# Late SWDGE loading of gate weights and gains, ordered gate products, and TensorE transposes for the last head group's value corners

A Trainium2 kernel in Tile, reviewed for correctness before it was run.

## The reference

~~~python
import jax, jax.numpy as jnp
from jax import lax
import numpy as np
D_MODEL = 2048
BATCH = 1
SEQ = 256
DEPTH = 2
N_HEADS = 16
HEAD_DIM = D_MODEL // N_HEADS
D_FF = 4 * D_MODEL
N_META = 16
BLOCK = 128
N_A_LAYERS = DEPTH // 2
N_B_LAYERS = DEPTH - N_A_LAYERS
RMS_EPS = 1e-6
FGATE_BIAS_LO = 1.0
FGATE_BIAS_HI = 6.0
kernel_name = "yoco_fox_stickbreak_hybrid"
def rms_norm(x, g):
    xf = x.astype(jnp.float32)
    y = xf * lax.rsqrt(jnp.mean(xf * xf, axis=-1, keepdims=True) + RMS_EPS)
    return (y * g.astype(jnp.float32)).astype(x.dtype)
def split_heads(t):
    b, l, _ = t.shape
    return t.reshape(b, l, N_HEADS, HEAD_DIM)
def query_blocks(total_len):
    bounds = [(0, N_META)]
    for start in range(N_META, total_len, BLOCK):
        bounds.append((start, min(start + BLOCK, total_len)))
    return bounds
def forgetting_attention(q, k, v, cum_logf):
    scale = HEAD_DIM ** -0.5
    outs = []
    for qs, qe in query_blocks(q.shape[1]):
        s = jnp.einsum('bqhd,bkhd->bhqk', q[:, qs:qe], k[:, :qe]).astype(jnp.float32) * scale
        s = s + cum_logf[:, :, qs:qe, None] - cum_logf[:, :, None, :qe]
        q_pos = jnp.arange(qs, qe)
        k_pos = jnp.arange(qe)
        mask = k_pos[None, :] <= q_pos[:, None]
        s = jnp.where(mask, s, -jnp.inf)
        p = jax.nn.softmax(s, axis=-1).astype(v.dtype)
        outs.append(jnp.einsum('bhqk,bkhd->bqhd', p, v[:, :qe]))
    return jnp.concatenate(outs, axis=1)
def stick_breaking_attention(q, k, v):
    scale = HEAD_DIM ** -0.5
    outs = []
    for qs, qe in query_blocks(q.shape[1]):
        z = jnp.einsum('bqhd,bkhd->bhqk', q[:, qs:qe], k[:, :qe]).astype(jnp.float32) * scale
        q_pos = jnp.arange(qs, qe)
        k_pos = jnp.arange(qe)
        mask = k_pos[None, :] < q_pos[:, None]
        log_beta = jax.nn.log_sigmoid(z)
        log_one_minus = jnp.where(mask, jax.nn.log_sigmoid(-z), 0.0)
        suffix = lax.cumsum(log_one_minus, axis=3, reverse=True) - log_one_minus
        a = jnp.where(mask, jnp.exp(log_beta + suffix), 0.0).astype(v.dtype)
        outs.append(jnp.einsum('bhqk,bkhd->bqhd', a, v[:, :qe]))
    return jnp.concatenate(outs, axis=1)
def squared_relu_mlp(h, w_up, w_down):
    u = h @ w_up
    return jnp.square(jax.nn.relu(u)) @ w_down
def setup_inputs(seed: int = 0) -> dict:
    key = jax.random.key(seed)
    ks = jax.random.split(key, 16)
    f32 = jnp.float32
    d_in_scale = D_MODEL ** -0.5
    x = jax.random.normal(ks[0], (BATCH, SEQ, D_MODEL), f32)
    meta_tokens = jax.random.normal(ks[1], (N_META, D_MODEL), f32)
    norm_attn = 1.0 + 0.02 * jax.random.normal(ks[2], (DEPTH, D_MODEL), f32)
    norm_mlp = 1.0 + 0.02 * jax.random.normal(ks[3], (DEPTH, D_MODEL), f32)
    w_up = jax.random.normal(ks[4], (DEPTH, D_MODEL, D_FF), f32) * d_in_scale
    w_down = jax.random.normal(ks[5], (DEPTH, D_FF, D_MODEL), f32) * (D_FF ** -0.5)
    fox_w_in = jax.random.normal(ks[6], (N_A_LAYERS, D_MODEL, 3 * D_MODEL + N_HEADS), f32) * d_in_scale
    fox_b_f = (jnp.linspace(FGATE_BIAS_LO, FGATE_BIAS_HI, N_HEADS, dtype=f32)[None, :]
               + 0.1 * jax.random.normal(ks[7], (N_A_LAYERS, N_HEADS), f32))
    fox_w_o = jax.random.normal(ks[8], (N_A_LAYERS, D_MODEL, D_MODEL), f32) * d_in_scale
    kv_norm = 1.0 + 0.02 * jax.random.normal(ks[9], (D_MODEL,), f32)
    w_kv = jax.random.normal(ks[10], (D_MODEL, 2 * D_MODEL), f32) * d_in_scale
    sb_w_q = jax.random.normal(ks[11], (N_B_LAYERS, D_MODEL, D_MODEL), f32) * d_in_scale
    sb_w_o = jax.random.normal(ks[12], (N_B_LAYERS, D_MODEL, D_MODEL), f32) * d_in_scale
    final_norm = 1.0 + 0.02 * jax.random.normal(ks[13], (D_MODEL,), f32)
    return {"x": x, "meta_tokens": meta_tokens, "norm_attn": norm_attn, "norm_mlp": norm_mlp,
            "w_up": w_up, "w_down": w_down, "fox_w_in": fox_w_in, "fox_b_f": fox_b_f,
            "fox_w_o": fox_w_o, "kv_norm": kv_norm, "w_kv": w_kv, "sb_w_q": sb_w_q,
            "sb_w_o": sb_w_o, "final_norm": final_norm}
def reference(x, meta_tokens, norm_attn, norm_mlp, w_up, w_down, fox_w_in, fox_b_f, fox_w_o,
              kv_norm, w_kv, sb_w_q, sb_w_o, final_norm):
    b = x.shape[0]
    meta = jnp.broadcast_to(meta_tokens[None].astype(x.dtype), (b, N_META, D_MODEL))
    h = jnp.concatenate([meta, x], axis=1)
    length = h.shape[1]
    shared_k = None
    shared_v = None
    for layer in range(DEPTH):
        a = rms_norm(h, norm_attn[layer])
        if layer < N_A_LAYERS:
            i = layer
            proj = a @ fox_w_in[i]
            q, k, v, f_logit = jnp.split(proj, [D_MODEL, 2 * D_MODEL, 3 * D_MODEL], axis=-1)
            logf = jax.nn.log_sigmoid(f_logit.astype(jnp.float32) + fox_b_f[i].astype(jnp.float32))
            cum_logf = jnp.cumsum(logf, axis=1).transpose(0, 2, 1)
            o = forgetting_attention(split_heads(q), split_heads(k), split_heads(v), cum_logf)
            h = h + o.reshape(b, length, D_MODEL) @ fox_w_o[i]
        else:
            if layer == N_A_LAYERS:
                c = rms_norm(h, kv_norm)
                k_s, v_s = jnp.split(c @ w_kv, 2, axis=-1)
                shared_k = split_heads(k_s)
                shared_v = split_heads(v_s)
            i = layer - N_A_LAYERS
            q = split_heads(a @ sb_w_q[i])
            o = stick_breaking_attention(q, shared_k, shared_v)
            h = h + o.reshape(b, length, D_MODEL) @ sb_w_o[i]
        h = h + squared_relu_mlp(rms_norm(h, norm_mlp[layer]), w_up[layer], w_down[layer])
    return rms_norm(h, final_norm)[:, N_META:]
_drawn_inputs = setup_inputs
def setup_inputs(seed=0):
    import zlib
    import numpy as np
    out = dict(_drawn_inputs(seed))
    spreads = {}
    factors = {'norm_attn': 4.969, 'kv_norm': 6.2, 'final_norm': 7.708, 'norm_mlp': 3.262}
    for name, (base, spread) in spreads.items():
        noise = np.random.default_rng([zlib.crc32(name.encode()), seed]).standard_normal(out[name].shape)
        drawn = base * np.exp(spread * noise) if base else spread * noise
        out[name] = __import__('jax').numpy.asarray(drawn.astype(out[name].dtype))
    for name, factor in factors.items():
        out[name] = (out[name] * factor).astype(out[name].dtype)
    return out
~~~

## The kernel before

This version passed the check below.

~~~python
import math
from contextlib import ExitStack
import concourse.bass as bass
import concourse.tile as tile
from concourse import mybir
from concourse._compat import with_exitstack
from concourse.masks import make_identity
F32 = mybir.dt.float32
F32R = mybir.dt.float32r
AF = mybir.ActivationFunctionType
ALU = mybir.AluOpType
AX = mybir.AxisListType
P = 128
D = 2048
NC = D // P
M = 16
S = 256
T = M + S
EPS = 1e-6
BIG = 1.0e30
QSCALE = 1.0 / math.sqrt(P)
N_FF = 4
ROWS = {0: (48, 368), M: (0, 320)}
SPAN = 6
XROW = 640
G_M0, G_KV, G_A1, G_M1, G_FIN = range(5)
G_A0 = None
@with_exitstack
def yoco_kernel(ctx: ExitStack, tc: tile.TileContext, hT_in, gains, b_f, w_f, w_qkv0, w_o0, w_up, w_dn,
                w_kv, w_q1, w_o1, outT):
    nc = tc.nc
    const = ctx.enter_context(tc.tile_pool(name="const", bufs=1))
    wraw = ctx.enter_context(tc.tile_pool(name="wraw", bufs=4))
    align = ctx.enter_context(tc.tile_pool(name="align", bufs=1))
    wspl = ctx.enter_context(tc.tile_pool(name="wspl", bufs=4))
    xs = ctx.enter_context(tc.tile_pool(name="xs", bufs=2))
    tmp = ctx.enter_context(tc.tile_pool(name="tmp", bufs=2))
    att = ctx.enter_context(tc.tile_pool(name="att", bufs=2))
    pacc = ctx.enter_context(tc.tile_pool(name="pacc", bufs=4, space=bass.MemoryType.PSUM))
    patt = ctx.enter_context(tc.tile_pool(name="patt", bufs=4, space=bass.MemoryType.PSUM))
    nc.scalar.preload_act_table_set("natural_log_exp_and_others")
    rows = const.tile([P, (1 + T) * NC], F32, name="rows")
    g_a0 = rows[:, :NC]
    hT = rows[:, NC:].rearrange("p (c t) -> p c t", c=NC)
    g_sb = const.tile([P, 5, NC], F32, name="g_sb")
    bf_sb = const.tile([NC, 1], F32, name="bf_sb")
    mean_w = const.tile([P, P], F32, name="mean_w")
    nc.vector.memset(mean_w, 1.0 / D)
    mean_r = const.tile([P, P], F32R, name="mean_r")
    nc.vector.tensor_copy(mean_r, mean_w)
    idle = patt.tile([P, 512], F32, tag="patt", name="idle")
    for _ in range(9):
        nc.tensor.matmul(idle[:, :P], mean_w, mean_w, start=True, stop=True)
    ident = const.tile([P, P], F32, name="ident")
    make_identity(nc, ident)
    maskA = const.tile([P, 416], F32, name="maskA")
    nc.gpsimd.memset(maskA, 0.0)
    nc.gpsimd.affine_select(out=maskA[:, 0:144], in_=maskA[:, 0:144], compare_op=ALU.is_ge, fill=BIG,
                            base=M, pattern=[[-1, 144]], channel_multiplier=1)
    nc.gpsimd.affine_select(out=maskA[:, 144:416], in_=maskA[:, 144:416], compare_op=ALU.is_ge, fill=BIG,
                            base=M + P, pattern=[[-1, T]], channel_multiplier=1)
    maskM = const.tile([P, 4, 32], F32, name="maskM")
    nc.gpsimd.memset(maskM, 0.0)
    nc.gpsimd.affine_select(out=maskM, in_=maskM, compare_op=ALU.is_ge, fill=BIG, base=0,
                            pattern=[[-32, 4], [-1, 32]], channel_multiplier=1)
    nc.gpsimd.affine_select(out=maskM, in_=maskM, compare_op=ALU.is_ge, fill=BIG, base=31,
                            pattern=[[32, 4], [0, 32]], channel_multiplier=-1)
    maskB = const.tile([P, 416], F32, name="maskB")
    nc.gpsimd.memset(maskB, 0.0)
    nc.gpsimd.affine_select(out=maskB[:, 0:144], in_=maskB[:, 0:144], compare_op=ALU.is_gt, fill=-BIG,
                            base=M, pattern=[[-1, 144]], channel_multiplier=1)
    nc.gpsimd.affine_select(out=maskB[:, 144:416], in_=maskB[:, 144:416], compare_op=ALU.is_gt, fill=-BIG,
                            base=M + P, pattern=[[-1, T]], channel_multiplier=1)
    maskD = const.tile([P, 8, M], F32, name="maskD")
    nc.gpsimd.memset(maskD, 1.0)
    nc.gpsimd.affine_select(out=maskD, in_=maskD, compare_op=ALU.is_ge, fill=0.0, base=0,
                            pattern=[[-M, 8], [0, M]], channel_multiplier=1)
    nc.gpsimd.affine_select(out=maskD, in_=maskD, compare_op=ALU.is_ge, fill=0.0, base=M - 1,
                            pattern=[[M, 8], [0, M]], channel_multiplier=-1)
    pad = align.tile([P, 16], F32, name="pad")
    nc.gpsimd.memset(pad, 0.0)
    class Split:
        def __init__(self, label, t0):
            n = T - t0
            self.t0 = t0
            rows = xs.tile([P, NC * XROW + 64], F32R, tag="x", name=f"x_{label}")
            hi, lo = ROWS[t0]
            o = min(hi, lo)
            rows = rows[:, o:o + NC * XROW].rearrange("p (c t) -> p c t", c=NC)
            self.hi, self.lo = (rows[:, :, k - o:k - o + n] for k in (hi, lo))
            if t0:
                self.wide = {}
                for name, k in (("hi", hi), ("lo", lo)):
                    nc.gpsimd.tensor_copy(rows[:, 0, k - o + n:k - o + n + SPAN], pad[:, :SPAN])
                    self.wide[name] = rows[:, 0, k - o:k - o + n + SPAN]
    def split_chunk(sp, gi, c):
        g = g_a0[:, c:c + 1] if gi is None else g_sb[:, gi, c:c + 1]
        if sp is xa and c == 0:
            nc.vector.tensor_scalar(sp.hi[:, c], hT[:, c, sp.t0:], g, None, op0=ALU.mult)
        else:
            nc.scalar.activation(sp.hi[:, c], hT[:, c, sp.t0:], AF.Copy, scale=g)
        nc.vector.scalar_tensor_tensor(out=sp.lo[:, c], in0=hT[:, c, sp.t0:], scalar=g,
                                       in1=sp.hi[:, c].bitcast(F32), op0=ALU.mult, op1=ALU.subtract)
    class Norm:
        def __init__(self, label, t0):
            self.label, self.t0 = label, t0
            self.acc = tmp.tile([P, T], F32, tag="ssq", bufs=1, name=f"ssq_{label}")
        def add(self, c):
            t0 = self.t0
            if c == 0:
                nc.scalar.activation(self.acc[:, t0:], hT[:, c, t0:], AF.Square)
                return
            sq = tmp.tile([P, T], F32, tag="sq", name=f"sq_{self.label}_{c}")
            nc.scalar.activation(sq[:, t0:], hT[:, c, t0:], AF.Square)
            nc.vector.tensor_tensor(out=self.acc[:, t0:], in0=self.acc[:, t0:], in1=sq[:, t0:], op=ALU.add)
        def finish(self):
            n = T - self.t0
            ps = patt.tile([P, 512], F32, tag="patt", name=f"pms_{self.label}")
            hi, lo = (tmp.tile([P, T], F32R, tag="sq", name=f"ss{x}_{self.label}")[:, :n] for x in ("h", "l"))
            nc.scalar.activation(hi, self.acc[:, self.t0:], AF.Copy)
            nc.vector.tensor_tensor(out=lo, in0=self.acc[:, self.t0:], in1=hi.bitcast(F32), op=ALU.subtract)
            nc.tensor.matmul(ps[:, :n], mean_r, hi, start=True, stop=False)
            nc.tensor.matmul(ps[:, :n], mean_r, lo, start=False, stop=True)
            a = tmp.tile([P, T], F32, tag="sq", name=f"rs_a_{self.label}")
            y = tmp.tile([P, T], F32, tag="rs_y", bufs=1, name=f"rs_y_{self.label}")
            t = tmp.tile([P, T], F32, tag="sq", name=f"rs_t_{self.label}")
            r = tmp.tile([P, T], F32, tag="rstd", name=f"rstd_{self.label}")
            nc.vector.tensor_scalar(a[:, :n], ps[:, :n], EPS, None, op0=ALU.add)
            nc.scalar.activation(y[:, :n], a[:, :n], AF.Ln)
            nc.scalar.activation(y[:, :n], y[:, :n], AF.Exp, scale=-0.5)
            nc.vector.tensor_tensor(out=t[:, :n], in0=y[:, :n], in1=y[:, :n], op=ALU.mult)
            nc.vector.tensor_tensor(out=t[:, :n], in0=t[:, :n], in1=a[:, :n], op=ALU.mult)
            nc.vector.tensor_scalar(t[:, :n], t[:, :n], -0.5, 1.5, op0=ALU.mult, op1=ALU.add)
            nc.vector.tensor_tensor(out=r[:, self.t0:], in0=y[:, :n], in1=t[:, :n], op=ALU.mult)
            return r
    uid = [0]
    queued, pinned = [], [False]
    def gemm_matmul(*args, **kw):
        ins = nc.tensor.matmul(*args, **kw).ins
        if queued and pinned[0]:
            tc.add_manual_dep(ins, queued[0].name, mybir.DependencyInfo(mybir.DependencyClass.NoSync,
                                                                        mybir.DependencyReason.DATA))
        queued[:] = [ins]
    def behind(ins):
        tc.add_manual_dep(ins.ins, queued[0].name, mybir.DependencyInfo(mybir.DependencyClass.NoSync,
                                                                        mybir.DependencyReason.DATA))
    def gemm_group(wblk, sp, t0, evac, before={}, after={}, load_x=None, widen=False, mid={}):
        uid[0] += 1
        u = uid[0]
        accs = [pacc.tile([P, 512], F32, tag="acc", name=f"acc_{u}_{m}") for m in range(4)]
        n = T - t0
        for kb in range(4):
            src_w = wblk[kb].rearrange("p (k c) -> p k c", k=4)
            if kb in before:
                before[kb]()
            piece = 1 if load_x is not None and kb < 2 else 2
            raws = [wraw.tile([P, 2, 512], F32, tag="raw", name=f"raw_{u}_{kb}_{hf}") for hf in range(2)]
            for k0 in range(0, 4, piece):
                if load_x is not None:
                    load_x(range(4 * kb + k0, 4 * kb + k0 + piece))
                if load_x is not None and kb == k0 == 0:
                    for c0 in (0, 256):
                        nc.scalar.dma_start(raws[0][:, 0, c0:c0 + 256], src_w[:, 0, c0:c0 + 256])
                else:
                    nc.sync.dma_start(raws[k0 // 2][:, k0 % 2:k0 % 2 + piece], src_w[:, k0:k0 + piece])
            parts = []
            for hf in range(2):
                whi = wspl.tile([P, 2 * 576], F32R, tag="whi", name=f"whi_{u}_{kb}_{hf}")
                wlo = wspl.tile([P, 2, 576], F32R, tag="wlo", name=f"wlo_{u}_{kb}_{hf}")
                if t0:
                    whi = whi.rearrange("p (k c) -> p k c", k=2)[:, :, 16:528]
                    wlo = wlo[:, :, 16:528]
                else:
                    whi = whi[:, :1024].rearrange("p (k c) -> p k c", k=2)
                    wlo = wlo[:, :, :512]
                boxes = [(o, piece, 0, 512) for o in range(0, 2, piece)]
                if load_x is not None and kb == hf == 0:
                    boxes = [(o, 1, c0, c0 + 256) for o in range(2) for c0 in (0, 256)]
                for o, no, c0, c1 in boxes:
                    if load_x is not None and kb == c0 == 0:
                        if hf == o == 0:
                            split_chunk(xa, G_A0, 0)
                        else:
                            with tc.issue_after(on_act.ins), tc.issue_after(on_dve.ins):
                                split_chunk(xa, G_A0, 2 * hf + o)
                    src = raws[hf][:, o:o + no, c0:c1]
                    hp, lp = whi[:, o:o + no, c0:c1], wlo[:, o:o + no, c0:c1]
                    on_act = nc.scalar.activation(hp, src, AF.Copy)
                    on_dve = nc.vector.tensor_tensor(out=lp, in0=src, in1=hp.bitcast(F32), op=ALU.subtract)
                parts.append((whi, wlo))
            if kb in after:
                with tc.issue_after(on_act.ins), tc.issue_after(on_dve.ins):
                    after[kb]()
            if load_x is not None and kb == 0:
                runs = [([0], range(2)), ([0], range(2, 4))] + [([kc], range(4)) for kc in range(1, 4)]
            elif kb in (0, 3):
                runs = [(range(4), [m]) for m in range(4)]
            else:
                runs = [(range(2 * hf, 2 * hf + 2), range(4)) for hf in range(2)]
            pinned[0] = load_x is None
            for part, (kcs, ms) in enumerate(runs):
                if part == 1 and kb in mid:
                    mid[kb]()
                if load_x is not None:
                    pinned[0] = kb == 0 and part < 2
                if t0 or pinned[0] and load_x is not None:
                    series = [(w, x, kc, m) for w, x in ((0, "hi"), (0, "lo"), (1, "hi")) for m in ms for kc in kcs]
                else:
                    series = [(w, x, kc, m) for m in ms for kc in kcs for w, x in ((0, "hi"), (0, "lo"), (1, "hi"))]
                for i, (w, x, kc, m) in enumerate(series):
                    over = SPAN if widen and kb == m == 0 and i in (0, 4, 8) else 0
                    rhs = sp.wide[x] if over else getattr(sp, x)[:, 4 * kb + kc]
                    gemm_matmul(accs[m][:, :n + over], parts[kc // 2][w][:, kc % 2, m * P:(m + 1) * P], rhs,
                                start=kb == kc == w == 0 and x == "hi", stop=kb == kc == 3 and w == 1)
                if kb == 3:
                    for m in ms:
                        evac(m, accs[m][:, :n])
    def residual_add(c, acc, t0):
        nc.vector.tensor_tensor(out=hT[:, c, t0:], in0=acc, in1=hT[:, c, t0:], op=ALU.add)
    norm = Norm("a0", 0)
    xa = Split("a0", 0)
    box = {}
    def load_x(chunks):
        c0, n = chunks[0], len(chunks)
        first, end = (NC + c * T if c else 0 for c in (c0, c0 + n))
        nc.sync.dma_start(rows[:, first:end], hT_in[:, first:end])
        for c in chunks:
            if c >= 4:
                split_chunk(xa, G_A0, c)
    def first_norm(kb):
        if kb == 1:
            box["wf"] = load_gates()
        for c in range(4 * kb, 4 * kb + 4):
            norm.add(c)
    fq_sb = const.tile([P, 2, NC], F32, name="fq_sb")
    fqm_sb = const.tile([P, 4], F32, name="fqm_sb")
    f_dram = tc.dram_tile([NC, T], F32, name="f_dram")
    def load_gates():
        nc.scalar.dma_start(bf_sb, b_f)
        nc.scalar.dma_start(g_sb, gains)
        wf_sb = att.tile([P, NC, NC], F32, tag="qs", name="wf_sb")
        wf = att.tile([P, NC, 2 * NC], F32, tag="qs", name="wf")
        nc.scalar.dma_start(wf_sb, w_f)
        nc.vector.memset(wf, 0.0)
        nc.vector.tensor_tensor(out=wf[:, :, :NC], in0=wf_sb, op=ALU.mult,
                                in1=g_a0.unsqueeze(2).to_broadcast([P, NC, NC]))
        both = att.tile([P, P], F32, tag="pk", bufs=3, name="both")[:, :NC]
        nc.vector.tensor_reduce(out=both, in_=ident.rearrange("p (b h) -> p h b", h=2 * NC)[:, :NC], op=ALU.add, axis=AX.X)
        return wf, both
    def gate_products():
        wf, _ = box["wf"]
        pf = box["pf"] = patt.tile([P, 512], F32, tag="patt", name="pf")
        for k in range(NC):
            i = 32 * (k % 4)
            nc.tensor.matmul(pf[i:i + 32, :T], wf[:, k, :], hT[:, k], start=k < 4, stop=k >= NC - 4)
    def forget_gates(parts):
        pf = patt.tile([P, 512], F32, tag="patt", name="pf_sum")
        nc.tensor.matmul(pf[:NC, :T], box["wf"][1], parts, start=True, stop=True)
        fx = tmp.tile([P, T], F32, tag="relu", name="fx")[:NC]
        fe = tmp.tile([P, T], F32, tag="u2", name="fe")[:NC]
        fc = tmp.tile([P, T], F32, tag="relu", name="fc")[:NC]
        nc.vector.tensor_scalar(fx, pf[:NC, :T], bf_sb, None, op0=ALU.add)
        nc.scalar.activation(fe, fx, AF.Abs)
        nc.scalar.activation(fe, fe, AF.Exp, scale=-1.0)
        nc.scalar.activation(fe, fe, AF.Ln, bias=1.0)
        nc.vector.scalar_tensor_tensor(out=fx, in0=fx, scalar=0.0, in1=fe, op0=ALU.min, op1=ALU.subtract)
        nc.vector.memset(fe, 0.0)
        nc.vector.tensor_tensor_scan(out=fc, data0=fx, data1=fe, initial=0.0, op0=ALU.add, op1=ALU.add)
        pf = patt.tile([P, 512], F32, tag="patt", name="pfq")
        for b in range(2):
            nc.tensor.transpose(pf[:, b * NC:(b + 1) * NC], fc[:, M + b * P:M + (b + 1) * P], ident[:NC, :NC])
        nc.vector.tensor_copy(fq_sb, pf[:, :2 * NC].rearrange("p (b h) -> p b h", b=2))
        nc.scalar.dma_start(f_dram, fc)
    def meta_gates():
        for g in range(4):
            nc.scalar.dma_start(fqm_sb[:, g:g + 1], f_dram[4 * g:4 * g + 4, :32].rearrange("h (t o) -> h t o", o=1))
    def split_q(q, label):
        parts = [att.tile([P, 4, P], F32R, tag="qs", name=f"q{x}_{label}") for x in ("h", "l")]
        nc.scalar.activation(parts[0], q, AF.Copy)
        nc.vector.tensor_tensor(out=parts[1], in0=q, in1=parts[0].bitcast(F32), op=ALU.subtract)
        return parts
    def keys(label):
        kT = att.tile([P, 4, T], F32, tag="kT", bufs=1, name=f"kT{label}")
        kh, kl = (att.tile([P, 4, T], F32R, tag="kv", name=f"k{x}{label}") for x in ("h", "l"))
        def evac(m, acc):
            nc.vector.tensor_tensor(out=kT[:, m, :], in0=acc, in1=box["rstd"], op=ALU.mult)
            nc.scalar.activation(kh[:, m, :], kT[:, m, :], AF.Copy)
            box["kl"] = nc.vector.tensor_tensor(out=kl[:, m, :], in0=kT[:, m, :], in1=kh[:, m, :].bitcast(F32),
                                                op=ALU.subtract)
        return kT, (kh, kl), evac
    def scores(q, qs, kT, ks, j, label):
        ps = patt.tile([P, 512], F32, tag="patt", name=f"ps_{label}_{j}")
        nc.tensor.matmul(ps[:, :144], q[:, j, :], kT[:, j, :144], start=True, stop=True)
        for i, (a, b) in enumerate(((0, 0), (0, 1), (1, 0))):
            nc.tensor.matmul(ps[:, 144:416], qs[a][:, j, :], ks[b][:, j, :], start=i == 0, stop=i == 2)
        return ps
    def turned(s, label):
        sb, pt = (att.tile([P, 4, 416], F32, tag="s", bufs=3, name=f"{t}_{label}").rearrange("p h k -> p (h k)")[:, :1536]
                  for t in ("sb", "pt"))
        src, out = (t.rearrange("p (u k) -> p u k", k=P) for t in (sb, pt))
        def piece(first, last):
            if first == 0:
                for o, u, n in ((0, 0, P), (144, P, 2 * P)):
                    nc.vector.transpose(out=sb.rearrange("p (h k) -> p h k", h=4)[:, :, u:u + n], in_=s[:, :, o:o + n])
            for i in range(first, last):
                a, b = 32 * (i // 4), 32 * (i % 4)
                nc.scalar.activation(out[b:b + 32, :, a:a + 32], src[a:a + 32, :, b:b + 32], AF.Copy)
        pt = pt.rearrange("p (h k) -> p h k", h=4)
        probs = [pt]
        def divide():
            hi, lo = (att.tile([P, 4, 416], F32R, tag="s", bufs=3, name=f"p{t}_{label}")[:, :, :2 * P] for t in ("h", "l"))
            nc.scalar.activation(hi, pt[:, :, :2 * P], AF.Copy)
            nc.vector.tensor_tensor(out=lo, in0=pt[:, :, :2 * P], in1=hi.bitcast(F32), op=ALU.subtract)
            probs.extend((hi, lo))
        return probs, piece, divide
    def values(label):
        vT = att.tile([P, 4, T], F32, tag="kv", name=f"vT{label}")
        return vT, lambda m, acc: nc.vector.tensor_tensor(out=vT[:, m, :], in0=acc, in1=box["rstd"], op=ALU.mult)
    def token_major(vT, label):
        vt = att.tile([P, 4, T], F32, tag="kv", name=f"vt_{label}")[:, :, :2 * P]
        out, src = (t.rearrange("p h (b t) -> p h b t", t=P) for t in (vt, vT[:, :, :2 * P]))
        def piece(first, last):
            for i in range(first, last):
                a, b = 32 * (i // 4), 32 * (i % 4)
                nc.vector.transpose(out=out[b:b + 32, :, :, a:a + 32], in_=src[a:a + 32, :, :, b:b + 32])
        vals = [out]
        def divide():
            vs = att.tile([P, 4, T], F32R, tag="kv", name=f"vs_{label}")
            hi, lo = (vs[:, :, t:t + P] for t in (0, P))
            nc.scalar.activation(hi, out[:, :, 0, :], AF.Copy)
            nc.vector.tensor_tensor(out=lo, in0=out[:, :, 0, :], in1=hi.bitcast(F32), op=ALU.subtract)
            vals.extend((hi, lo))
        return vals, piece, divide
    def early(turn_p, plan):
        return {kb: (lambda a=a, b=b: turn_p(a, b)) for kb, (a, b) in plan.items()}
    def turns(turn_p, turn_v, p, v, divided=True):
        def piece(kb):
            for (turn, divide), plan in ((turn_p, p), (turn_v, v)):
                if kb in plan:
                    turn(*plan[kb])
                if divided and kb == max(plan):
                    divide()
        return {kb: (lambda kb=kb: piece(kb)) for kb in range(4)}
    PLANS = {0: ({2: (0, 4), 3: (4, 8)}, {0: (8, 12), 1: (12, 16)}, {0: (0, 4), 1: (4, 10), 2: (10, 16)}),
             2: ({3: (0, 4)}, {0: (4, 8), 1: (8, 12), 2: (12, 16)}, {1: (0, 5), 2: (5, 10), 3: (10, 16)}),
             1: ({3: (0, 4)}, {0: (4, 8), 1: (8, 12), 2: (12, 16)}, {0: (0, 2), 1: (2, 9), 2: (9, 16)})}
    def corner_probs(packed, label):
        pm = tmp.tile([P, 32], F32, tag="corner", bufs=1, name=f"pm_{label}")
        for b in range(0, P, 32):
            nc.vector.transpose(out=pm[b:b + 32, :], in_=packed[P - 32:P, b:b + 32])
        pm_sb = tmp.tile([P, T], F32, tag="u2", name=f"pm_sb_{label}")[:, :2 * P]
        nc.vector.tensor_tensor(out=pm_sb[:, :P].rearrange("p (b q) -> p b q", q=M), in1=maskD, op=ALU.mult,
                                in0=pm[:, 32 - M:].unsqueeze(1).to_broadcast([P, 8, M]))
        return pm_sb
    def outputs(g, ao, p, v, pm_sb, vm_sb, label):
        pc = patt.tile([P, 512], F32, tag="patt", name=f"pc_{label}")
        behind(nc.tensor.matmul(pc[:, :P], vm_sb, pm_sb, start=True, stop=True))
        nc.scalar.copy(pm_sb, pc[:, :P])
        for pr in range(2):
            po = patt.tile([P, 2, 256], F32, tag="patt", name=f"po_{label}_{pr}")
            for i in range(2):
                j = 2 * pr + i
                wide = [(v[1][:, j], p[1][:, j]), (v[1][:, j], p[2][:, j]), (v[2][:, j], p[1][:, j])] if len(v) == 3 else [
                    (v[0][:, j, 0, :], p[0][:, j, :2 * P])]
                for k, (vk, pk) in enumerate(wide):
                    ins = nc.tensor.matmul(po[:, i, :], vk, pk, start=i == k == 0, stop=False)
                    if i == k == 0:
                        behind(ins)
                nc.tensor.matmul(po[:, i, P:], v[0][:, j, 1, :], p[0][:, j, 2 * P:], start=False, stop=i == 1)
            last = po.rearrange("p i (c q) -> p (i c) q", c=2)[:, :, P - M:]
            nc.vector.tensor_tensor(out=last, in0=last, op=ALU.add,
                                    in1=pm_sb[:, 64 * pr:64 * pr + 64].rearrange("p (s q) -> p s q", q=M))
            put_split(ao, 4 * g + 2 * pr, 2, M, S, po)
    def packed(src, label):
        n = src.shape[2]
        t = att.tile([P, P], F32, tag="pk", bufs=3, name=f"pk_{label}")[:, :4 * n]
        nc.gpsimd.tensor_copy(t.rearrange("p (h t) -> p h t", h=4), src)
        return t
    def corners(a, b, label):
        t = att.tile([P, P], F32, tag="pk", bufs=3, name=f"pk_{label}")
        for i, src in enumerate((a, b)):
            nc.gpsimd.tensor_copy(t.rearrange("p (h c t) -> p h c t", h=4, c=2)[:, :, i, :], src)
        return t
    def turned_corners(parts, out, label):
        n = len(parts)
        ct = tmp.tile([P, T], F32, tag="u2", name=f"ct_{label}")[:, :n * P].rearrange("p (s k) -> p s k", s=n)
        for i, src in enumerate(parts):
            nc.vector.transpose(out=ct[:, i], in_=src)
        out = out.rearrange("p (s k) -> p s k", s=n)
        for a in range(0, P, 32):
            for b in range(0, P, 32):
                copy = nc.scalar.copy if n == 2 and a < 64 else nc.gpsimd.tensor_copy
                copy(out[b:b + 32, :, a:a + 32], ct[a:a + 32, :, b:b + 32])
    def last_keys(vT):
        return vT[:, :, M:].rearrange("p h (c t) -> p h c t", c=2)[:, :, :, P - M:]
    def put_split(sp, h, nh, t, n, src):
        hi, lo = (x[:, h:h + nh, t - sp.t0:t - sp.t0 + n] for x in (sp.hi, sp.lo))
        nc.scalar.activation(hi, src, AF.Copy)
        nc.vector.tensor_tensor(out=lo, in0=src, in1=hi.bitcast(F32), op=ALU.subtract)
    ao = Split("o0", 0)
    late, turning = [], {}
    for g in range(4):
        qT = att.tile([P, 4, T], F32, tag="qT", bufs=4, name=f"qT0_{g}")
        def evac_q(m, acc, qT=qT):
            nc.vector.scalar_tensor_tensor(out=qT[:, m, :], in0=acc, scalar=-QSCALE, in1=box["rstd"],
                                           op0=ALU.mult, op1=ALU.mult)
        if g == 0:
            gemm_group(w_qkv0[0], xa, 0, lambda m, acc, qT=qT: nc.scalar.copy(qT[:, m, :], acc),
                       after={kb: (lambda kb=kb: first_norm(kb)) for kb in range(4)}, load_x=load_x)
            gate_products()
            box["rstd"] = norm.finish()
            parts = tmp.tile([P, T], F32, tag="relu", name="parts")
            nc.vector.tensor_tensor(out=parts, in0=box["pf"][:, :T], in1=box["rstd"], op=ALU.mult)
            for m in range(4):
                evac_q(m, qT[:, m, :])
            forget_gates(parts)
        else:
            gemm_group(w_qkv0[3 * g], xa, 0, evac_q, {2: late[0]}, turning)
        qs = split_q(qT[:, :, M + P:], f"0_{g}")
        for f in late[1:]:
            f()
        fk = att.tile([P, 4, T], F32, tag="qT", bufs=4, name=f"fk_{g}")
        nc.scalar.dma_start(fk, f_dram[4 * g:4 * g + 4, :].unsqueeze(0).to_broadcast([P, 4, T]))
        if g == 0:
            meta_gates()
        s = att.tile([P, 4, 416], F32, tag="s", bufs=3, name=f"s_{g}")
        def decays(j):
            for i, (o, n) in enumerate(((0, 144), (144, T))):
                box["s"] = nc.vector.scalar_tensor_tensor(out=s[:, j, o:o + n], in0=fk[:, j, :n],
                                                          scalar=fq_sb[:, i, 4 * g + j:4 * g + j + 1],
                                                          in1=maskA[:, o:o + n], op0=ALU.subtract, op1=ALU.add)
        kT, ks, evac_k = keys(f"0_{g}")
        gemm_group(w_qkv0[3 * g + 1], xa, 0, evac_k,
                   after={j: (lambda j=j: decays(j)) for j in range(4)} if g else {})
        if g == 0:
            for j in range(4):
                with tc.issue_after(box["kl"].ins):
                    decays(j)
        for j in range(4):
            h = 4 * g + j
            ps = scores(qT[:, :, M:M + P], qs, kT, ks, j, f"0_{g}")
            st = att.tile([P, 4], F32, tag="st", name=f"st_{h}")
            for i, (o, n) in enumerate(((0, 144), (144, T))):
                nc.vector.tensor_tensor_reduce(out=s[:, j, o:o + n], in0=ps[:, o:o + n], in1=s[:, j, o:o + n],
                                               scale=1.0, scalar=3.0e38, op0=ALU.add, op1=ALU.min,
                                               accum_out=st[:, i:i + 1])
                nc.scalar.activation(s[:, j, o:o + n], s[:, j, o:o + n], AF.Exp, bias=st[:, i:i + 1], scale=-1.0,
                                     accum_out=st[:, 2 + i:3 + i])
            nc.vector.reciprocal(st[:, 2:4], st[:, 2:4])
            for i, (o, n) in enumerate(((0, 144), (144, T))):
                nc.vector.tensor_scalar(s[:, j, o:o + n], s[:, j, o:o + n], st[:, 2 + i:3 + i], None, op0=ALU.mult)
        qm = packed(qT[:, :, :32], f"qm_{g}")
        s0 = tmp.tile([P, T], F32, tag="sq", name=f"s0_{g}")[:, :P]
        def meta(g=g, qm=qm, kT=kT, s0=s0, fk=fk, last=box["s"]):
            ps = patt.tile([P, 512], F32, tag="patt", name=f"ps0_{g}")
            behind(nc.tensor.matmul(ps[:, :P], qm, kT[:, :, :32], start=True, stop=True))
            st = att.tile([P, 4], F32, tag="st", name=f"st0_{g}")
            with tc.issue_after(last.ins):
                nc.vector.scalar_tensor_tensor(out=s0.rearrange("p (h k) -> p h k", h=4), in0=fk[:, :, :32],
                                               scalar=fqm_sb[:, g:g + 1], in1=maskM, op0=ALU.subtract, op1=ALU.add)
            nc.vector.tensor_tensor_reduce(out=s0, in0=ps[:, :P], in1=s0, scale=1.0,
                                           scalar=3.0e38, op0=ALU.add, op1=ALU.min, accum_out=st[:, 0:1])
            nc.scalar.activation(s0, s0, AF.Exp, bias=st[:, 0:1], scale=-1.0, accum_out=st[:, 1:2])
            nc.vector.reciprocal(st[:, 1:2], st[:, 1:2])
            nc.vector.tensor_scalar(s0, s0, st[:, 1:2], None, op0=ALU.mult)
        sm = corners(s[:, :, P:144], s[:, :, 400:416], f"sm_0_{g}")
        probs, *turn_p = turned(s, f"0_{g}")
        vT, evac_v = values(f"0_{g}")
        plan = PLANS[0 if g else 2]
        gemm_group(w_qkv0[3 * g + 2], xa, 0, evac_v, {2: meta}, early(turn_p[0], plan[0]))
        vals, *turn_v = token_major(vT, f"0_{g}")
        vm_sb = tmp.tile([P, T], F32, tag="relu", name=f"vm_sb_{g}")[:, :2 * P]
        turned_corners([vT[:, :, 0:32], last_keys(vT)], vm_sb, f"0_{g}")
        def small(g=g, vm_sb=vm_sb, sm=sm, s0=s0, box=box):
            box["pm"] = pm_sb = corner_probs(sm, f"0_{g}")
            nc.vector.transpose(out=pm_sb[:, P:], in_=s0)
            po = patt.tile([P, 512], F32, tag="patt", name=f"pom_{g}")
            behind(nc.tensor.matmul(po[:, :P], vm_sb[:, :P], pm_sb[:, P:], start=True, stop=True))
            put_split(ao, 4 * g, 4, 0, M, po[:, :P].rearrange("p (h q) -> p h q", h=4)[:, :, :M])
        turning = turns(turn_p, turn_v, *plan[1:])
        late = [small, lambda g=g, probs=probs, vals=vals, vm_sb=vm_sb, box=box:
                outputs(g, ao, probs, vals, box["pm"][:, :P], vm_sb[:, P:], f"0_{g}")]
    def out_proj(w, ao, t0, gi, label, late, turning):
        norm = Norm(label, t0)
        xm = Split(label, t0)
        for g in range(4):
            def evac(m, acc, g=g):
                c = 4 * g + m
                residual_add(c, acc, t0)
                split_chunk(xm, gi, c)
                norm.add(c)
            gemm_group(w[g], ao, t0, evac, {2: late[0]} if g == 0 else {},
                       turning if g == 0 else {}, widen=t0 == M, mid={2: late[1]} if g == 0 else {})
        return xm, norm
    def mlp(layer, xm, norm, t0, last_evac):
        box = {}
        def get_rstd():
            box["r"] = norm.finish()
        for f in range(N_FF):
            u = Split(f"u{layer}_{f}", t0)
            for g in range(4):
                def evac(m, acc, g=g):
                    c = 4 * g + m
                    r = tmp.tile([P, T], F32, tag="relu", name=f"relu_{layer}_{f}_{c}")
                    u2 = tmp.tile([P, T], F32, tag="u2", name=f"u2_{layer}_{f}_{c}")
                    nc.vector.scalar_tensor_tensor(out=r[:, t0:], in0=acc, scalar=0.0, in1=box["r"][:, t0:],
                                                   op0=ALU.max, op1=ALU.mult)
                    nc.scalar.activation(u2[:, t0:], r[:, t0:], AF.Square)
                    nc.scalar.activation(u.hi[:, c], u2[:, t0:], AF.Copy)
                    nc.vector.tensor_tensor(out=u.lo[:, c], in0=u2[:, t0:], in1=u.hi[:, c].bitcast(F32),
                                            op=ALU.subtract)
                gemm_group(w_up[layer, f, g], xm, t0, evac, {2: get_rstd} if f == g == 0 else {},
                           widen=t0 == M and g % 2 == 1)
            for g in range(4):
                def evac(m, acc, g=g):
                    if layer and f == N_FF - 1 and g == m == 3:
                        last_chunk(acc)
                        return
                    residual_add(4 * g + m, acc, t0)
                    if f == N_FF - 1:
                        last_evac(4 * g + m)
                gemm_group(w_dn[layer, f, g], u, t0, evac, widen=t0 == M and g % 2 == 1)
    xm, norm_m = out_proj(w_o0, ao, 0, G_M0, "m0", late, turning)
    norm1 = Norm("a1", 0)
    def after_layer0(c):
        if c == 0:
            box["xq"] = Split("a1", M)
        split_chunk(box["xq"], G_A1, c)
        norm1.add(c)
    mlp(0, xm, norm_m, 0, after_layer0)
    xq = box["xq"]
    xc = Split("kv", 0)
    def get_rstd1():
        box["rstd"] = norm1.finish()
    qT1 = [att.tile([P, 4, T], F32, tag="qT", bufs=4, name=f"qT1_{g}") for g in range(4)]
    for g in range(4):
        def evac_q1(m, acc, g=g):
            q = qT1[g][:, m, :S]
            nc.vector.scalar_tensor_tensor(out=q, in0=acc, scalar=QSCALE, in1=box["rstd"][:, M:],
                                           op0=ALU.mult, op1=ALU.mult)
        def split_c(kb, g=g):
            for c in ([4 * kb + g - 1] if g < 3 else [4 * kb + 2, 4 * kb + 3]):
                split_chunk(xc, G_KV, c)
        gemm_group(w_q1[g], xq, M, evac_q1, {2: get_rstd1} if g == 0 else {},
                   after={kb: (lambda kb=kb: split_c(kb)) for kb in range(4)} if g else {}, widen=g > 0)
    ao = Split("o1", M)
    late, turning = [], {}
    for g in range(4):
        kT, ks, evac_k = keys(f"1_{g}")
        gemm_group(w_kv[2 * g], xc, 0, evac_k, {1: late[0], 3: late[1]} if late else {}, turning)
        q = qT1[g]
        qs = split_q(q[:, :, P:S], f"1_{g}")
        s, e, r = (att.tile([P, 4, 416], F32, tag="s", bufs=3, name=f"{t}1_{g}") for t in ("s", "e", "r"))
        for pr in range(2):
            two = slice(2 * pr, 2 * pr + 2)
            for j in range(2 * pr, 2 * pr + 2):
                ps = scores(q[:, :, :P], qs, kT, ks, j, f"1_{g}")
                nc.vector.tensor_tensor(out=s[:, j, :], in0=ps[:, :416], in1=maskB, op=ALU.add)
            nc.scalar.activation(e[:, two], s[:, two], AF.Abs)
            nc.scalar.activation(e[:, two], e[:, two], AF.Exp, scale=-1.0)
            nc.scalar.activation(e[:, two], e[:, two], AF.Ln, bias=1.0)
            nc.scalar.activation(r[:, two], s[:, two], AF.Relu)
            for j in range(2 * pr, 2 * pr + 2):
                for o, n in ((0, 144), (144, T)):
                    back = slice(o + n - 1, o - 1 if o else None, -1)
                    nc.vector.tensor_tensor_scan(out=r[:, j, back], data0=r[:, j, back], data1=e[:, j, back],
                                                 initial=0.0, op0=ALU.add, op1=ALU.add)
            nc.vector.tensor_tensor(out=r[:, two], in0=s[:, two], in1=r[:, two], op=ALU.subtract)
            nc.scalar.activation(r[:, two], r[:, two], AF.Exp)
        sm = corners(r[:, :, P:144], r[:, :, 400:416], f"sm_1_{g}")
        probs, *turn_p = turned(r, f"1_{g}")
        vT, evac_v = values(f"1_{g}")
        gemm_group(w_kv[2 * g + 1], xc, 0, evac_v, after=early(turn_p[0], PLANS[1][0]))
        vc = corners(vT[:, :, P:144], vT[:, :, 256:T], f"vc1_{g}") if g == 3 else None
        vals, *turn_v = token_major(vT, f"1_{g}")
        vm_sb = tmp.tile([P, T], F32, tag="relu", name=f"vm1_sb_{g}")[:, :P]
        if g < 3:
            turned_corners([last_keys(vT)], vm_sb, f"1_{g}")
        def small(g=g, vc=vc, vm_sb=vm_sb, sm=sm, box=box):
            box["pm"] = corner_probs(sm, f"1_{g}")
            if g < 3:
                return
            pv = patt.tile([P, 512], F32, tag="patt", name=f"pvc_{g}")
            behind(nc.tensor.transpose(pv[:, :P], vc, ident))
            nc.scalar.copy(vm_sb, pv[:, :P])
        turning = turns(turn_p, turn_v, *PLANS[1][1:], divided=g < 3)
        late = [small, lambda g=g, probs=probs, vals=vals, vm_sb=vm_sb, box=box:
                outputs(g, ao, probs, vals, box["pm"][:, :P], vm_sb, f"1_{g}")]
    xm, norm_m = out_proj(w_o1, ao, M, G_M1, "m1", late, turning)
    pms = patt.tile([P, 512], F32, tag="patt", name="pms_fin")
    box = {}
    def add_squares(src, first):
        for b in range(2):
            ins = nc.tensor.matmul(pms[:, b:b + 1], src[:, M + b * P:M + (b + 1) * P], mean_w[:, 0:1],
                                   start=first and b == 0, stop=False)
            behind(ins)
            queued[:] = [ins.ins]
    normf = Norm("fin", M)
    def last_evac(c):
        if c < NC - 2:
            normf.add(c)
        else:
            sq = box["sq"] = tmp.tile([P, T], F32, tag="sq", name=f"sq_fin_{c}")
            nc.scalar.activation(sq[:, M:], hT[:, c, M:], AF.Square)
        nc.scalar.activation(hT[:, c, M:], hT[:, c, M:], AF.Copy, scale=g_sb[:, G_FIN, c:c + 1])
    eps = tmp.tile([P, 1], F32, tag="eps", bufs=1, name="eps")
    nc.vector.memset(eps, EPS)
    def last_chunk(acc):
        c = NC - 1
        add_squares(normf.acc, True)
        add_squares(box["sq"], False)
        sq = tmp.tile([P, T], F32, tag="sq", name=f"sq_fin_{c}")
        for b in range(2):
            t = slice(M + b * P, M + (b + 1) * P)
            nc.vector.tensor_tensor(out=hT[:, c, t], in0=acc[:, b * P:(b + 1) * P], in1=hT[:, c, t], op=ALU.add)
            nc.scalar.activation(sq[:, t], hT[:, c, t], AF.Square)
            queued[:] = [nc.tensor.matmul(pms[:, b:b + 1], sq[:, t], mean_w[:, 0:1], start=False, stop=b == 1).ins]
        nc.scalar.activation(hT[:, c, M:], hT[:, c, M:], AF.Copy, scale=g_sb[:, G_FIN, c:c + 1])
    mlp(1, xm, norm_m, M, last_evac)
    fin = tmp.tile([P, 16, 2], F32, tag="fin", bufs=1, name="fin")
    y, t, rs = (fin[:, i, :] for i in range(3))
    nc.scalar.activation(y, pms[:, :2], AF.Ln, bias=eps)
    nc.scalar.activation(y, y, AF.Exp, scale=-0.5)
    nc.vector.scalar_tensor_tensor(out=t, in0=pms[:, :2], scalar=EPS, in1=y, op0=ALU.add, op1=ALU.mult)
    nc.vector.scalar_tensor_tensor(out=t, in0=t, scalar=-0.5, in1=y, op0=ALU.mult, op1=ALU.mult)
    nc.vector.scalar_tensor_tensor(out=rs, in0=t, scalar=1.5, in1=y, op0=ALU.add, op1=ALU.mult)
    warm = patt.tile([P, 512], F32, tag="patt", name="warm")
    for _ in range(4):
        behind(nc.tensor.matmul(warm[:, :P], mean_w, mean_w, start=True, stop=True))
    prs = []
    for i in range(2):
        pr = patt.tile([P, 512], F32, tag="patt", name=f"pr_fin_{i}")
        for b in range(2):
            nc.tensor.matmul(pr[:, b * P:(b + 1) * P], rs[:, b:b + 1].to_broadcast([P, P]), ident,
                             start=True, stop=True)
        prs.append(pr[:, :S])
    ob = xs.tile([P, NC * XROW + 64], F32, tag="x", name="ob")[:, :NC * S].rearrange("p (c t) -> p c t", c=NC)
    pr_sb = tmp.tile([P, T], F32, tag="relu", name="pr_sb")[:, :S]
    nc.scalar.copy(pr_sb, prs[1])
    for c, n in [(0, 1), (1, 1), (2, 2), (4, 2), (6, 2), (12, 2), (14, 2)]:
        nc.vector.tensor_tensor(out=ob[:, c:c + n, :S], in0=hT[:, c:c + n, M:], op=ALU.mult,
                                in1=prs[0].unsqueeze(1).to_broadcast([P, n, S]))
        nc.sync.dma_start(outT[:, c:c + n, :], ob[:, c:c + n, :S])
    for c in (8, 10):
        nc.gpsimd.tensor_tensor(out=ob[:, c:c + 2, :S], in0=hT[:, c:c + 2, M:], op=ALU.mult,
                                in1=pr_sb.unsqueeze(1).to_broadcast([P, 2, S]))
        nc.scalar.dma_start(outT[:, c:c + 2, :], ob[:, c:c + 2, :S])
def _blocks(w):
    import numpy as np
    n = w.shape[1] // 512
    b = w.reshape(4, 4, P, n, 512).transpose(3, 0, 2, 1, 4)
    return np.ascontiguousarray(b).reshape(n, 4, P, 2048)
def _feature_major(a):
    return a.T.reshape(NC, P, a.shape[0]).transpose(1, 0, 2)
def kernel(x, meta_tokens, norm_attn, norm_mlp, w_up, w_down, fox_w_in, fox_b_f, fox_w_o, kv_norm, w_kv,
           sb_w_q, sb_w_o, final_norm):
    import numpy as np
    import concourse.bacc as bacc
    from concourse.bass_utils import run_bass_kernel_spmd
    f = np.asarray
    x, meta_tokens, norm_attn, norm_mlp = f(x), f(meta_tokens), f(norm_attn), f(norm_mlp)
    w_up, w_down, fox_w_in, w_kv = f(w_up), f(w_down), f(fox_w_in), f(w_kv)
    gains = np.stack([norm_attn[0], norm_mlp[0], f(kv_norm), norm_attn[1], norm_mlp[1], f(final_norm)])
    qkv = _blocks(fox_w_in[0][:, :3 * D]).reshape(3, 4, 4, P, 2048)
    kv = _blocks(w_kv).reshape(2, 4, 4, P, 2048)
    arrays = {
        "gains": gains[1:].reshape(5, NC, P).transpose(2, 0, 1),
        "hT_in": np.concatenate([gains[0].reshape(NC, P).T,
                                 _feature_major(np.concatenate([meta_tokens, x[0]], axis=0)).reshape(P, NC * T)], axis=1),
        "b_f": f(fox_b_f).reshape(NC, 1),
        "w_f": fox_w_in[0][:, 3 * D:].reshape(NC, P, NC).transpose(1, 0, 2),
        "w_qkv0": qkv.transpose(1, 0, 2, 3, 4).reshape(12, 4, P, 2048),
        "w_o0": _blocks(f(fox_w_o)[0]),
        "w_up": np.stack([_blocks(w).reshape(4, 4, 4, P, 2048) for w in w_up]),
        "w_dn": np.stack([[_blocks(w[i * D:(i + 1) * D]) for i in range(N_FF)] for w in w_down]),
        "w_kv": kv.transpose(1, 0, 2, 3, 4).reshape(8, 4, P, 2048),
        "w_q1": _blocks(f(sb_w_q)[0]),
        "w_o1": _blocks(f(sb_w_o)[0]),
    }
    arrays = {k: np.ascontiguousarray(arrays[k]) for k in ("hT_in", "gains", *(k for k in arrays if k not in ("hT_in", "gains")))}
    nc = bacc.Bacc("TRN2", target_bir_lowering=False, num_devices=1, dynamic_dma_scratch_size=1024)
    args = [nc.dram_tensor(k, v.shape, mybir.dt.from_np(v.dtype), kind="ExternalInput").ap()
            for k, v in arrays.items()]
    out = nc.dram_tensor("outT", (P, NC, S), F32, kind="ExternalOutput").ap()
    with tile.TileContext(nc, schedule_with_timeline_sim=True) as tc:
        yoco_kernel(tc, *args, out)
    r = run_bass_kernel_spmd(nc, [arrays], core_ids=[0])
    got = r.results[0]["outT"]
    return np.ascontiguousarray(got.transpose(2, 1, 0).reshape(1, S, D))
~~~

## The change

The small gate, bias and gain loads move from the ScalarE DMA queue to the GpSimd queue. One-element copies from chunk 13 of the hidden state hold them back so that they do not compete with the first activation and weight loads. The gate matmuls are chained behind the first projection so that they cannot stall it. For the last head group of layer 0, the value corners are packed on GpSimd and transposed on TensorE instead of by block copies, and the corner work in both output projections starts one k-block earlier.

~~~diff
--- before.py
+++ after.py
@@ -227,21 +227,23 @@
         for c in chunks:
             if c >= 4:
                 split_chunk(xa, G_A0, c)
     def first_norm(kb):
-        if kb == 1:
+        if kb == 3:
             box["wf"] = load_gates()
         for c in range(4 * kb, 4 * kb + 4):
             norm.add(c)
     fq_sb = const.tile([P, 2, NC], F32, name="fq_sb")
     fqm_sb = const.tile([P, 4], F32, name="fqm_sb")
     f_dram = tc.dram_tile([NC, T], F32, name="f_dram")
     def load_gates():
-        nc.scalar.dma_start(bf_sb, b_f)
-        nc.scalar.dma_start(g_sb, gains)
         wf_sb = att.tile([P, NC, NC], F32, tag="qs", name="wf_sb")
         wf = att.tile([P, NC, 2 * NC], F32, tag="qs", name="wf")
-        nc.scalar.dma_start(wf_sb, w_f)
+        for t, n in ((wf_sb[:, 0], P), (bf_sb, NC), (g_sb[:, 0], P)):
+            nc.gpsimd.tensor_copy(t[:n, :1], hT[:n, 13, :1])
+        nc.gpsimd.dma_start(wf_sb, w_f)
+        nc.gpsimd.dma_start(bf_sb, b_f)
+        nc.gpsimd.dma_start(g_sb, gains)
         nc.vector.memset(wf, 0.0)
         nc.vector.tensor_tensor(out=wf[:, :, :NC], in0=wf_sb, op=ALU.mult,
                                 in1=g_a0.unsqueeze(2).to_broadcast([P, NC, NC]))
         both = att.tile([P, P], F32, tag="pk", bufs=3, name="both")[:, :NC]
@@ -251,9 +253,11 @@
         wf, _ = box["wf"]
         pf = box["pf"] = patt.tile([P, 512], F32, tag="patt", name="pf")
         for k in range(NC):
             i = 32 * (k % 4)
-            nc.tensor.matmul(pf[i:i + 32, :T], wf[:, k, :], hT[:, k], start=k < 4, stop=k >= NC - 4)
+            ins = nc.tensor.matmul(pf[i:i + 32, :T], wf[:, k, :], hT[:, k], start=k < 4, stop=k >= NC - 4)
+            behind(ins)
+            queued[:] = [ins.ins]
     def forget_gates(parts):
         pf = patt.tile([P, 512], F32, tag="patt", name="pf_sum")
         nc.tensor.matmul(pf[:NC, :T], box["wf"][1], parts, start=True, stop=True)
         fx = tmp.tile([P, T], F32, tag="relu", name="fx")[:NC]
@@ -467,13 +471,23 @@
         probs, *turn_p = turned(s, f"0_{g}")
         vT, evac_v = values(f"0_{g}")
         plan = PLANS[0 if g else 2]
         gemm_group(w_qkv0[3 * g + 2], xa, 0, evac_v, {2: meta}, early(turn_p[0], plan[0]))
+        if g == 3:
+            vm, vc = packed(vT[:, :, 0:32], f"vm_{g}"), corners(vT[:, :, P:144], vT[:, :, 256:T], f"vc_{g}")
         vals, *turn_v = token_major(vT, f"0_{g}")
         vm_sb = tmp.tile([P, T], F32, tag="relu", name=f"vm_sb_{g}")[:, :2 * P]
-        turned_corners([vT[:, :, 0:32], last_keys(vT)], vm_sb, f"0_{g}")
-        def small(g=g, vm_sb=vm_sb, sm=sm, s0=s0, box=box):
+        if g < 3:
+            turned_corners([vT[:, :, 0:32], last_keys(vT)], vm_sb, f"0_{g}")
+        def small(g=g, corner=(vm, vc) if g == 3 else None, vm_sb=vm_sb, sm=sm, s0=s0, box=box):
             box["pm"] = pm_sb = corner_probs(sm, f"0_{g}")
+            if corner:
+                pv = patt.tile([P, 512], F32, tag="patt", name=f"pvm_{g}")
+                for i, src in enumerate(corner):
+                    ins = nc.tensor.transpose(pv[:, i * P:(i + 1) * P], src, ident)
+                    if i == 0:
+                        behind(ins)
+                nc.scalar.copy(vm_sb, pv[:, :2 * P])
             nc.vector.transpose(out=pm_sb[:, P:], in_=s0)
             po = patt.tile([P, 512], F32, tag="patt", name=f"pom_{g}")
             behind(nc.tensor.matmul(po[:, :P], vm_sb[:, :P], pm_sb[:, P:], start=True, stop=True))
             put_split(ao, 4 * g, 4, 0, M, po[:, :P].rearrange("p (h q) -> p h q", h=4)[:, :, :M])
@@ -488,9 +502,9 @@
                 c = 4 * g + m
                 residual_add(c, acc, t0)
                 split_chunk(xm, gi, c)
                 norm.add(c)
-            gemm_group(w[g], ao, t0, evac, {2: late[0]} if g == 0 else {},
+            gemm_group(w[g], ao, t0, evac, {1: late[0]} if g == 0 else {},
                        turning if g == 0 else {}, widen=t0 == M, mid={2: late[1]} if g == 0 else {})
         return xm, norm
     def mlp(layer, xm, norm, t0, last_evac):
         box = {}
~~~

## The check

The check is the build for the chip, then a run in the instruction-level simulator with its race detector on. The run must end, and the outputs must be finite and agree with the reference within bounds. The ways it can end:

A. it passes
B. a data race: two accesses to the same memory (SBUF, PSUM or DRAM) that nothing orders, a PSUM bank conflict among them
C. a semaphore race: a wait that different increments can meet, or an increment or clear that is not ordered with a wait and can change what the wait sees
D. deadlock or hang: instructions wait on each other for ever, whether the build finds the cycle, the simulator stops, or the run times out
E. NaN or inf turns up in an output or on the way
F. wrong values: finite, but they differ from the reference by more than the check allows
G. a read of memory that was never written or still holds another tile's data, or an access out of bounds
H. the build refuses the kernel: no space, an operand or instruction that the hardware rules do not allow, or a check of the builder such as low-precision accumulation
I. the chip stops the program with an error

## The review, before the run

**Delayed loads.** `load_gates` now runs in `first_norm(3)`. By then `load_x` for chunks 12 and 13 has been traced, so `hT[:n, 13, :1]` is a read of loaded data. At the old place, kb 1, it would have come before the load.
- The copies write `[128,1]`, `[16,1]` and `[128,1]` corners of `wf_sb`, `bf_sb` and `g_sb`. The DMAs then overwrite the whole tiles. Tile orders each copy before its DMA (write after write) and each DMA before its readers.
- `g_sb` is first read in `out_proj`, because `G_A0` takes `g_a0` from `rows`. `bf_sb` is first read in `forget_gates`. Both reads come later in the trace.
- `issue_after` covers only ACT and DVE, so the Pool instructions gain no edge. The DVE memset and multiply go behind the kb 3 weight split, which depends on none of them.

**SWDGE scratch.** These are the first GpSimd DMAs here, and the build sets `dynamic_dma_scratch_size=1024`. This is the place that deserves the least trust.
- At 16 bytes per descriptor, a 1024-byte ring line holds 64.
- `w_f` is contiguous at 1024 bytes per partition: 128 rows over 16 engines plus completion gives 9. `gains` (320 contiguous bytes) gives 9 and `b_f` about 2.
- That is about 20 per engine with all three in flight, so it fits.
- If the `[P,16,16]` pattern were not merged to one run per partition, `w_f` alone would need 129. Both sides are contiguous there, so merging is expected.

**SBUF space.** No new tag or larger tile appears. The pools sum to about 226.9 kB per partition, against 229,376 − 1,024 bytes.

**Gate product order.** Each product is `behind` the previous TensorE instruction and becomes `queued[0]`.
- The chain is last projection matmul, 16 products, then first key matmul. The products need `wf` and `hT`, neither of which needs the key projection, so there is no cycle.
- `patt` first writes run `idle`, `pf`, `pms`, `pf_sum`, which fits four buffers. `pfq` reuses `idle`'s slot.
- The start and stop flags per 32-partition quadrant are unchanged.

**`pk` slots, three buffers.** For g = 3 the order is `qm`, `sm`, `vm`, `vc`.
- `sm_2` is freed by `small(2)` in the query gemm. `qm_3` is freed by `meta` at kb 2 of the value gemm.
- `sm`, `vm` and `vc` therefore occupy exactly three slots until `small(3)` reads them. No wait on a later reader arises.

**Corner layout.** `packed(vT[:, :, 0:32])` has columns h·32+t.
- `last_keys` selects columns 128–143 and 256–271, the same ranges as `corners(vT[:, :, P:144], vT[:, :, 256:T])`, in (h, c, t) order.
- A full 128×128 TensorE transpose gives the partition and feature layout that `turned_corners` built.
- Two fp32 transposes into disjoint columns of one bank do not accumulate. The second may clear written bits but not data. `pfq` already relies on this.
- `nc.scalar.copy(vm_sb, pv[:, :2 * P])` fills both halves before `vm_sb[:, :P]` and `vm_sb[:, P:]` are read.
- `vm_sb` for g = 3 now takes its `relu` slot at that copy. `vm_sb_2` was finished in `outputs(2)`, and no other `relu` tile is written in between.

**Earlier `small`.** At kb 1 it needs `sm`, `s0` and the corners, not the turned probabilities.
- `box["pm"]` is still set before `mid[2]` calls `outputs`.
- In `PLANS[0]` the value division falls in `after[2]`, which precedes `mid[2]`. The same holds for the turns of `PLANS[1]`.
- `put_split` writes ao chunks 12–15, which only kb 3 reads.
- Its matmuls are `behind` the last kb 0 matmul, which needs nothing from `small`.
- `small` and `outputs` need at most five `patt` tiles in sequence, each released by an evacuation.
- `u2`, `sq` and `corner` have no competing writer before `outputs`.

**Python and names.** `(vm, vc) if g == 3 else None` is evaluated only where both exist. The new tile names are unique.

**Numerics.** Data movement stays fp32, and no formula changes.

A 0.84, B 0.02, C 0.01, D 0.04, E 0.01, F 0.02, G 0.02, H 0.03, I 0.01.

Forecast: A

## The result

The version passed the check.

## An earlier try

An earlier version of this change read memory that it had not written, or went out of bounds:

~~~text
RuntimeError: Attempt to read data for sbuf tensor rows_83 (id: 6) accessed memory that's uninitialized
~~~

From that version to this one:

~~~diff
--- before.py
+++ after.py
@@ -228,7 +228,7 @@
             if c >= 4:
                 split_chunk(xa, G_A0, c)
     def first_norm(kb):
-        if kb == 1:
+        if kb == 3:
             box["wf"] = load_gates()
         for c in range(4 * kb, 4 * kb + 4):
             norm.add(c)
@@ -238,7 +238,8 @@
     def load_gates():
         wf_sb = att.tile([P, NC, NC], F32, tag="qs", name="wf_sb")
         wf = att.tile([P, NC, 2 * NC], F32, tag="qs", name="wf")
-        nc.gpsimd.tensor_copy(wf_sb[:, 0, :1], hT[:, 13, :1])
+        for t, n in ((wf_sb[:, 0], P), (bf_sb, NC), (g_sb[:, 0], P)):
+            nc.gpsimd.tensor_copy(t[:n, :1], hT[:n, 13, :1])
         nc.gpsimd.dma_start(wf_sb, w_f)
         nc.gpsimd.dma_start(bf_sb, b_f)
         nc.gpsimd.dma_start(g_sb, gains)
~~~

## Which parts matter

Each of these was run through the same check:

- the change without its part at lines 231 to 231 (from `if kb == 1:`) of the kernel before: read memory that it had not written, or went out of bounds ("RuntimeError: Attempt to read data for sbuf tensor rows_83 (id: 6) accessed memory that's uninitialized")
- the change without its part at lines 239 to 243 (from `nc.scalar.dma_start(bf_sb, b_f)`) of the kernel before: passed the check
- the change without its part at lines 255 to 255 (from `nc.tensor.matmul(pf[i:i + 32, :T], wf[:, k, :], hT[:, k], start=k < 4,`) of the kernel before: passed the check

## Why

The version passes. Two failing runs, and the passing run without the new loads, show which of the edited load lines the pass depends on.

**The hold-back read.** `nc.gpsimd.tensor_copy(t[:n, :1], hT[:n, 13, :1])` reads chunk 13 of `rows`. Tile derives dependencies from trace order, so the copy waits for the load only if that load was traced earlier.
- In `gemm_group`, trip `kb` traces `load_x` for chunks 4·kb to 4·kb+3 and only then calls `after[kb]`, which is `first_norm(kb)`.
- Chunk 13 is loaded in trip 3. After trip 1 only chunks 0 to 7 have been traced, and after trip 2 only chunks 0 to 11.
- `if kb == 3:` is therefore the only trip at which this copy has a writer before it.

The runs decide this point. The change with the old `if kb == 1:` stops with "Attempt to read data for sbuf tensor rows_83 (id: 6) accessed memory that's uninitialized". The earlier try, with one copy in place of three and the same `kb == 1`, stopped with the same message. `kb == 2` would be expected to fail likewise (not run).

**The loads.** Each copy writes one element per partition of the tile (for `bf_sb` that is all of it), and its DMA then overwrites the tile whole. The copy goes before the DMA, and the DMA goes before the readers, all in trace order.
- `bf_sb` is first read in `forget_gates`. `g_sb` is first read through `split_chunk` in `out_proj`, because `G_A0 = None` selects `g_a0` from `rows`.
- With lines 239 to 243 restored to ScalarE loads without the copies, still at `kb == 3`, the check passes. The copies and the new queue are thus not needed to pass the check; their stated purpose is to hold the loads back.

**The gate products.** `behind(ins)` and `queued[:] = [ins.ins]` put the sixteen products after the last traced matmul of the first query projection and before the first key matmul. Their inputs `wf` and `hT` need nothing from the key projection, so the chain closes no cycle. Without this part the check also passes, so data dependencies and the start and stop flags already give right sums.

**The corner transposes for g = 3.** `vm` is packed as (h, t) over 128 columns, and `vc` as (h, c, t) over columns 128–143 and 256–271, the ranges that `last_keys` selects.
- Both fp32 transposes go to disjoint columns of one `patt` bank and nothing accumulates, so a later start costs no data.
- `nc.scalar.copy(vm_sb, pv[:, :2 * P])` writes both halves of `vm_sb` before the `pom` and `pc` matmuls read them. Without that copy, `vm_sb` would have no writer for g = 3 and the matmuls would read a tile that nothing wrote (not run).
- Of the three `pk` buffers, `qm_3` is free after `meta`, which is called before kb 2 of the value projection. `sm`, `vm` and `vc` then hold the three slots until `small` reads them.

**The earlier `small`.** `{1: late[0]}` runs `small` before kb 1. It needs the packed corners and, in layer 0, `s0`, which exist by then.
- `box["pm"]` is set before `mid={2: late[1]}` calls `outputs`.
- The `put_split` writes reach `ao` chunks 12 to 15, which kb 3 alone reads.

No run isolates the corner transposes or the move to kb 1; every passing run of the change contains both. The evidence shows no timings, so it does not say whether the change made the kernel faster.

## On a chip

The Trainium skill's hang-debugging page says that too many descriptors for the SBUF carveout on the Pool queue can hang a kernel. These loads are the first GpSimd DMAs here, and the code sets `dynamic_dma_scratch_size=1024`. Nothing shown says whether the simulator models that ring, so whether it holds these three transfers on a chip is open.

## The review in hindsight

The review was right, and its first item held the deciding step: "`load_gates` now runs in `first_norm(3)`. By then `load_x` for chunks 12 and 13 has been traced". It also said of kb 1 that "it would have come before the load", which is exactly what the run without line 231 and the earlier try showed.

The corner, slot and `small` arguments fit the pass, though no run tests them singly.

One step is weaker than it reads. "At 16 bytes per descriptor, a 1024-byte ring line holds 64" takes the 16 bytes from a documented figure. The mapping of `dynamic_dma_scratch_size=1024` to a ring line is assumed, and so is the merging of `w_f` into one run per partition. The pass is consistent with that count but does not confirm it. The review did mark this as the place that deserves the least trust. The runs show that the sensitive place among the edited load lines was the trip number in `first_norm`.

## What to carry to other kernels

When a small read is added only to hold back other work, find the trip in which the bytes it reads are first written, and check that the read is traced after that write. Under Tile, a read traced before its producer does not wait for it; here it stopped as an uninitialized read. Count it out from the loop: which chunks' loads are traced before the point of the read in each trip, and which chunk index is read.
